# A change to a kernel

A Trainium2 kernel in raw Bass. Each change is traced through the code before it is run; then its result is given, and at the end why.

## The inputs

From the reference program:

~~~python
D_MODEL = 1024
BATCH = 1
SEQ = 256
DEPTH = 2
N_MIXERS = 2
N_SSM_LAYERS = (DEPTH + 1) // 2
N_ATTN_LAYERS = DEPTH // 2
SSM_WIDTH = D_MODEL
SSM_GROUP = 16
SSM_GROUPS = SSM_WIDTH // SSM_GROUP
SSM_STATE = 64
DT_MIN = 1e-3
DT_MAX = 1e-1
HEAD_DIM = 128
N_HEADS = D_MODEL // HEAD_DIM
ATTN_WIDTH = N_HEADS * HEAD_DIM
ROT_DIM = HEAD_DIM // 4
ROPE_THETA = 500000.0
MOBA_BLOCK = 256
MOBA_TOPK = 3
Q_CHUNK = 128
NORM_EPS = 1e-6
MLA_HEADS = 8
MLA_NOPE = 64
MLA_ROPE = 32
MLA_V = 64
MLA_Q_RANK = 256
MLA_KV_RANK = 128
Q_BLOCK = 128
CONV_CH = 512
CONV_WIDTH = 31
RET_HEADS = 4
RET_DK = 128
RET_DV = 256
RET_CHUNK = 128
FFN_HIDDEN = -(-8 * D_MODEL // (3 * 256)) * 256
N_BRANCH = 3
ROPE_BASE = 10000.0
EPS = 1e-6
IN_SPLITS = (MLA_Q_RANK, MLA_KV_RANK, MLA_ROPE, 2 * CONV_CH,
             RET_HEADS * RET_DK, RET_HEADS * RET_DK, RET_HEADS * RET_DV, RET_HEADS * RET_DV,
             N_BRANCH * D_MODEL)
_drawn_inputs = setup_inputs
def setup_inputs(seed=0):
    out = dict(first_inputs(seed))
    for name, value in second_inputs(seed + 1).items():
        if name != "x":
            out[name + "_2"] = value
    return out
def setup_inputs(seed=0):
    import zlib
    import numpy as np
    out = dict(_drawn_inputs(seed))
    spreads = {}
    factors = {'norm_g': 3.538,
     'ssm_a_re': 43.493,
     'ssm_b_glu': 8.0,
     'attn_q_gain': 8.0,
     'attn_k_gain': 8.0,
     'ln_ffn_post_2': 16.783,
     'mla_q_norm_2': 21.819,
     'mla_kv_norm_2': 8.0,
     'conv_ln_g_2': 22.512,
     'conv_ln_b_2': 23.856,
     'ret_gn_g_2': 27.552,
     'ln_mix_post_2': 8.0,
     'ln_ffn_pre_2': 3.658,
     'conv_b_dw_2': 8.0,
     'ret_decay_logits_2': 29.72}
    for name, (base, spread) in spreads.items():
        noise = np.random.default_rng([zlib.crc32(name.encode()), seed]).standard_normal(out[name].shape)
        drawn = base * np.exp(spread * noise) if base else spread * noise
        out[name] = __import__('jax').numpy.asarray(drawn.astype(out[name].dtype))
    for name, factor in factors.items():
        out[name] = (out[name] * factor).astype(out[name].dtype)
    return out
~~~

## The kernel

This version passes the check below. Parts that the changes do not touch are left out, as marked.

~~~python
import math
from contextlib import ExitStack
import numpy as np
import concourse.bass as bass
from concourse import mybir
F32 = mybir.dt.float32
F32R = mybir.dt.float32r
I32 = mybir.dt.int32
ALU = mybir.AluOpType
ACT = mybir.ActivationFunctionType
AX = mybir.AxisListType.X
P = 128
SEQ = 256
TT = SEQ // P
D = 1024
DT = D // P
# ... lines 17 to 21 left out
PARTS = 4
PQ = Q // PARTS
PCOLS = D // PARTS
JB = P // NSUB
GB = GROUPS // PARTS // JB
# ... lines 27 to 37 left out
FCH = 256
FFN_F = HT // 2 - 1
R, R0 = 6, 4
AHEAD = R - 2
SLOT = 1024
WHOLE = 16
# ... lines 44 to 46 left out
def weight_plan():
# ... lines 48 to 52 left out
    add("ssm_in.", 4, 512, DT)
    add("glu.", 2, 512, DT)
    add("ssm_out.", 2, 512, DT)
    for i in ATTN_ORDER:
        chunks.append((f"attn_in.{i}", 512, [(k, 2) for k in range(0, DT, 2)]))
    add("attn_out.", 2, 512, DT)
    for l in range(DEPTH2):
        add(f"L{l}.lat.", 1, QR + KVR + ROPE, DT)
        add(f"L{l}.glu.", 2, 512, DT)
        add(f"L{l}.uq.", 2, 384, QR // P)
        add(f"L{l}.ukv.", 2, 512, KVR // P)
        add(f"L{l}.ret.", 6, 512, DT)
        add(f"L{l}.gate.", 6, 512, DT)
        add(f"L{l}.mla_o.", 2, 512, 4)
        add(f"L{l}.ret_o.", 2, 512, DT)
        add(f"L{l}.conv_o.", 2, 512, 4)
        add(f"L{l}.out.", 2, 512, DT)
        add(f"L{l}.ffn.", HID // FCH, 2 * FCH, DT)
# ... lines 71 to 93 left out
NORMS = ["hn", "h1"] + [f"L{l}.{n}" for l in range(DEPTH2) for n in ("h", "h2")]
# ... lines 95 to 121 left out
def build(nc, stream, consts, x_in, ssm_ab, ssm_ldt, ssm_bc, rows, qk_gain, positions, decay, conv_p, lat_gain, out):
# ... lines 123 to 125 left out
    slots[a:a + DT] = [slots[n] for n in (a, a + 1, b, b + 1, a + 2, b + 2, a + 3, b + 3)]
    a, b = table["attn_out.0"]["first"], table["attn_out.1"]["first"]
    slots[a:a + DT] = [slots[n + k] for k in range(DT // 2) for n in (a, b)]
    for name, c in table.items():
        at = [n for n, x in enumerate(slots) if x["chunk"] == name]
        c["start"], c["end"] = at[0], at[-1] + 1
        c["par"] = 0 if WHOLE // 2 <= c["first"] < WHOLE else c["index"] % 2
    tiled = ["glu.0", "glu.1", "ssm_out.1", "attn_out.0", "attn_out.1"] + [f"L{l}.{n}.1" for l in range(DEPTH2) for n in ("conv_o", "out", "down")]
    tiled = {name: n + 1 for n, name in enumerate(tiled)}
    u_scr = nc.dram_tensor("u_scratch", [PARTS * JB, SEQ, GB * GROUP], F32, kind="Internal").ap()
    y_scr = nc.dram_tensor("y_scratch", [PARTS * JB, SEQ, GB * GROUP], F32, kind="Internal").ap()
    ctx = ExitStack()
    with ctx:
# ... lines 139 to 148 left out
        with ExitStack() as s0:
            c_alt = sb("c_mats_alt", [P, 4, PQ, SUB * GROUP], F32, s0)
            f0 = sb("hn_F", [P, DT, SEQ], F32, s0)
        w_hi = sb("weights_hi", [P, R, SLOT], F32R)
        place = [n % R0 if n < WHOLE else (n - WHOLE) % R for n in range(NS)]
        loads = [place[:n + 1].count(place[n]) for n in range(NS)]
        before = [max((m for m in range(n) if place[m] == place[n]), default=None) for n in range(NS)]
        def low(n, cols):
            return w_lo[:, place[n], cols]
# ... lines 158 to 171 left out
        with ExitStack() as s0:
            toep = sb("toeplitz", [P, 2, SUB, PCOLS], F32, s0)
        f_hi = sb("act_F_hi", [P, DT, SEQ], F32R)
        f_lo = sb("act_F_lo", [P, DT, SEQ], F32R)
        with ExitStack() as s1:
            uT = sb("u_T", [P, TT, D], F32, s1)
            zT = sb("z_T", [P, TT, D], F32, s1)
# ... lines 179 to 189 left out
            col_rows = sb("column_rows", [2 * DT, P], F32, s1)
            cols_F = sb("columns", [P, 2 * DT], F32, s1)
            d_pat = sb("d_pattern", [P, DT, GROUP], F32, s1)
# ... lines 193 to 204 left out
            gelu_w = sb("scan_more", [P, TT, PCOLS], F32, s1)
# ... lines 206 to 208 left out
            yT = hT
# ... lines 210 to 266 left out
        x_in4 = [sem(f"x_in{k}") for k in range(DT // 2)]
# ... lines 268 to 275 left out
        y_hi_made, y_lo_made = sem("y_hi_made"), sem("y_lo_made")
        y_landed = [sem(f"y_landed{k}") for k in range(PARTS)]
# ... lines 278 to 396 left out
        dve_steps = sem("dve_steps")
# ... lines 398 to 405 left out
        def stats_of(name, n):
            if name not in stat_cols:
                stat_cols[name] = (sum(k for _, k in stat_cols.values()), n)
            a = stat_cols[name][0]
            return stat[:, a:a + n]
# ... lines 411 to 464 left out
        halves = [slice(h * (D // 2), (h + 1) * (D // 2)) for h in range(2)]
# ... lines 466 to 472 left out
        def _(pe):
# ... lines 474 to 488 left out
            def wait_turned(n):
                if n > DT // 2:
                    pe.wait_ge(turned_lo, n - DT // 2)
# ... lines 492 to 505 left out
            def hidden_slot(s, par, hi, lo, first, last):
# ... lines 507 to 511 left out
                for kk in range(s["nk"]):
                    k = s["k"] + kk
                    for m in range(w // P):
                        cols = slice(kk * w + m * P, kk * w + (m + 1) * P)
                        wh, wl = w_hi[:, place[pos], cols], low(pos, cols)
# ... lines 517 to 521 left out
            def tile_slot(at, t):
# ... lines 523 to 527 left out
                if t == 0:
                    pe.wait_ge(lo_made, at + 1 - WHOLE)
# ... lines 530 to 532 left out
                for kk in range(s["nk"]):
                    k = k0 + s["k"] + kk
                    wh = w_hi[:, place[at], kk * w:(kk + 1) * w]
                    wl = low(at, slice(kk * w, (kk + 1) * w))
# ... lines 537 to 542 left out
            def run(n):
                nonlocal pos
                for _ in range(n):
# ... lines 546 to 549 left out
                    if pos < WHOLE:
                        i = whole_slot(s, par, first, last)
                    elif ".ffn." in s["chunk"] or s["chunk"] in ("attn_in.6", "attn_in.7"):
                        pe.wait_ge(lo_made, pos + 1 - WHOLE)
# ... lines 554 to 561 left out
            def by_tile(n, before):
                nonlocal pos
                a = pos
                for t in range(TT):
                    for j in range(n):
                        pos = a + j if t else a
                        for step in before.get((t, j), ()):
                            step()
                        name = slots[a + j]["chunk"]
                        i = tile_slot(a + j, t)
                        if t == TT - 1:
                            i.then_inc(slot_used, 1)
                        elif name in tiled and a + j == table[name]["end"] - 1:
                            i.then_inc(first_tile, 1)
                for j in range(n):
                    name = slots[a + j]["chunk"]
                    acc_user[table[name]["par"]] = name
                pos = a + n
# ... lines 580 to 627 left out
            pe.transpose(mixed_bank[0][:, 0:2 * DT], col_rows[:, :], const[0:2 * DT, C_ID:C_ID + 2 * DT]).then_inc(cols_turned, 1)
            mix_user[0] = (cols_copied, 1)
            def turned_x(k):
                turn("hn", k + 2, tiles_of(xT), lambda t, k: (x_in4[k // 2], 16), begin=k)
            turned_x(0)
            for n in range(DT // 2):
# ... lines 634 to 636 left out
                if n + 1 < DT // 2:
# ... lines 638 to 703 left out
            def states_part(qd):
# ... lines 705 to 707 left out
                for n in range(4):
                    for q in (0, 2, 4, 6, 1, 3, 5, 7):
                        for e in range(2):
                            o = turned_bank[e][32 * (q // 2):32 * (q // 2) + 32, (q % 2) * P:(q % 2 + 1) * P]
                            rowsel = slice(64 * e, 64 * e + 64)
                            i = pe.matmul(o, st[rowsel, qd % 2, n // 2, q, :], cm[rowsel, n, q, :], start=False,
                                          stop=(n == 3), skip_group_check=True)
                            if q == PQ - 1 and n == 3:
                                i.then_inc(y_ready, 1)
            def turned_y(part):
                for t in range(TT):
                    pe.wait_ge(y_landed[part], 16 * TT)
                b = mix(f"y{part}", y_lo_made, part + 1)
                for t in range(TT):
                    for kk in range(2):
                        i = pe.transpose(b[:, kk * SEQ + t * P:kk * SEQ + (t + 1) * P],
                                         yT[:, t, (2 * part + kk) * P:(2 * part + kk + 1) * P], ident)
                i.then_inc(mixed, 1)
            def glu_slot(part):
                pe.wait_ge(y_lo_made, part + 1)
                run(1)
            run(2)
            taps(0)
            run(1)
            turned_taps_and_b(0)
            run(1)
            turned_u(0)
            run(1)
            state_terms(0)
            taps(1)
            run(1)
            turned_taps_and_b(1)
            own_steps(0)
            states_part(0)
            turned_u(1)
            run(1)
            state_terms(1)
            taps(2)
            run(1)
            turned_taps_and_b(2)
            own_steps(1)
            states_part(1)
            turned_u(2)
            run(1)
            state_terms(2)
            taps(3)
            run(1)
            turned_taps_and_b(3)
            own_steps(2)
            turned_u(3)
            state_terms(3)
            states_part(2)
            run(2)
            own_steps(3)
            turned_y(0)
            turned_y(1)
            states_part(3)
            glu_slot(0)
            glu_slot(1)
            turned_y(2)
            glu_slot(0)
            glu_slot(1)
            glu_slot(2)
            turned_y(3)
            glu_slot(2)
            def turner(name, src, ready):
                return (lambda t, half: lambda: turn_tile(name, t, half, src, ready),
                        lambda t, half: lambda: tile_ready(name, t, half))
            def norm_turner(name, no):
# ... lines 777 to 784 stand in the diff
                        (1, 0): [have(1, 0)], (1, 2): [have(1, 1)]})
            run(ATTN_AHEAD - 4)
            def heads(tag, n_heads, dk, src_q, src_k, qk, probs, probs_t, base, masked, roped, gap, product):
                for i in range(n_heads + 1):
                    h, done = i - 1, base + i
                    if i < n_heads:
                        pe.wait_ge(*roped(i))
                        b = mix(f"{tag}.qk{i}", qk_copied, done + 1)
                        for n, src in enumerate((src_q, src_k)):
                            for t in range(TT):
                                x = pe.transpose(b[0:dk, (2 * n + t) * P:(2 * n + t + 1) * P], src(t, i), ident)
                        x.then_inc(mixed, 1)
                    gap()
                    if i > 0:
                        pe.wait_ge(probs_scaled, 2 * done)
                        b = mix(f"{tag}.pt{h}", probs_T_copied, done)
                        for qt in range(TT):
                            for kt in range(TT):
                                n = 2 * kt + qt
                                x = pe.transpose(b[:, n * P:(n + 1) * P], probs[:, h % 2, qt, kt * P:(kt + 1) * P], ident)
                        x.then_inc(mixed, 1)
                    if i < n_heads:
                        pe.wait_ge(qk_copied, done + 1)
                        b = mix(f"{tag}.s{i}", *((scores_masked, done + 1) if masked else (probs_made, 2 * done + 2)))
                        for qt in range(TT):
                            x = pe.matmul(b[:, qt * SEQ:(qt + 1) * SEQ], qk[0:dk, i % 2, qt * P:(qt + 1) * P],
                                          qk[0:dk, i % 2, SEQ:2 * SEQ], start=True, stop=True)
                        x.then_inc(mixed, 1)
                    gap()
                    if i > 0:
                        pe.wait_ge(probs_T_copied, done)
                        product(h, lambda kt: probs_t[:, h % 2, kt, :, :].rearrange("p q k -> p (q k)"))
            def attn_gap():
                if slots[pos]["chunk"].startswith("attn_out."):
                    pe.wait_ge(attn_lo, slots[pos]["k"] // 2 + 1)
                run(1)
            def attn_product(h, probs):
                pe.wait_ge(v_copied, 2 * (h // 4) + 2)
                b = mix(f"attn.o{h}", *((outs_copied, h + 1) if h < HEADS - 2 else (attn_rows, h - HEADS // 2 + 2)))
                for kt in range(TT):
                    x = pe.matmul(b[:, 0:SEQ], vT[:, kt, h * HD:(h + 1) * HD], probs(kt), start=(kt == 0), stop=(kt == TT - 1))
                x.then_inc(mixed, 1)
            heads("attn", HEADS, HD, lambda t, h: qT[:, t, h * HD:(h + 1) * HD], lambda t, h: kT[:, t, h * HD:(h + 1) * HD],
                  a_qk, a_p, a_pt, 0, True, lambda h: (attn_qk_roped, 4 * (h // 4) + 4), attn_gap, attn_product)
            go, have = norm_turner("L0.h", 2)
            by_tile(4, {(0, 0): [lambda: pe.wait_ge(attn_lo, HEADS // 2 - 1)], (0, 2): [lambda: pe.wait_ge(attn_lo, HEADS // 2 + 1)],
                        (1, 3): [go(0, 0), go(0, 1)]})
            for l in range(DEPTH2):
                by_tile(4, {(0, 0): [go(0, 0), go(0, 1), have(0, 0)] if l else [have(0, 0)], (0, 2): [have(0, 1)],
                            (0, 3): [go(1, 0), go(1, 1)], (1, 0): [have(1, 0)], (1, 2): [have(1, 1)]})
                run(7)
                turn(f"L{l}.lat", 3, tiles_of(cnT), lambda t, k: (lat_rows, 2 * l + t + 1))
                run(1)
                split_made()
                run(12)
                pe.wait_ge(conv_glu_rows, TT * (l + 1))
                for n in range(2):
                    b = mix(f"L{l}.cin{n}", conv_in, 2 * l + n + 1)
                    for kk in range(2):
                        for t in range(TT):
                            k = 2 * n + kk
                            x = pe.transpose(b[:, kk * SEQ + t * P:kk * SEQ + (t + 1) * P], conv_a[:, t, k * P:(k + 1) * P], ident)
                    x.then_inc(mixed, 1)
                pe.wait_ge(mla_roped, 2 * TT * (l + 1))
# ... lines 849 to 852 left out
                def mla_product(h, probs):
# ... lines 854 to 859 left out
                    both = slice(h - h % 2, h - h % 2 + 2)
# ... lines 861 to 930 left out
                go, have = turner(f"L{l}.merged", lambda t, k: gates[:, 0, t, k * P:(k + 1) * P],
                                  lambda t, half: (merged, 4 * l + 2 * half + t + 1))
                by_tile(2, {(0, 1): [go(0, 0)], (1, 0): [go(1, 0)], (1, 1): [go(0, 1)]})
                by_tile(4, {(0, 0): [have(0, 0)], (0, 2): [have(0, 1), go(1, 1)], (1, 0): [have(1, 0)], (1, 2): [have(1, 1)]})
                by_tile(4, {})
                go, have = norm_turner(f"L{l}.h2", 3 + 2 * l)
                by_tile(4, {(0, 0): [go(0, 0), go(0, 1), have(0, 0)], (0, 2): [have(0, 1)],
                            (0, 3): [go(1, 0), go(1, 1)], (1, 0): [have(1, 0)], (1, 2): [have(1, 1)]})
# ... lines 939 to 951 left out
                by_tile(4, {})
                if l + 1 < DEPTH2:
                    go, have = norm_turner(f"L{l + 1}.h", 4 + 2 * l)
            assert pos == NS, (pos, NS)
        @block.sync
        def _(sp):
# ... lines 958 to 971 left out
            def y_to_rows(qd):
# ... lines 973 to 975 left out
                cols = slice(qd * PCOLS, (qd + 1) * PCOLS)
                for t in range(TT):
                    sp.dma_start(yT[:, t, cols].rearrange("p (j d) -> p j d", j=JB),
                                 y_scr[JB * qd:JB * (qd + 1), t * P:(t + 1) * P, :].rearrange("j p d -> p j d")).then_inc(y_landed[qd], 16)
# ... lines 980 to 982 left out
            for s, d in enumerate(slots):
                n = d["nk"] * d["width"]
                if s < DT // 2:
                    cols = slice(s * 2 * P, (s + 1) * 2 * P)
                    sp.dma_start(xT[:, :, cols], x_in[:, :, cols]).then_inc(x_in4[s], 16)
# ... lines 988 to 991 left out
                if s == DT // 2 + 2:
# ... lines 993 to 997 left out
                else:
                    if s >= WHOLE:
                        sp.wait_ge(c_mats_made, PARTS)
                        sp.wait_ge(c_paired, 2 * PARTS)
# ... lines 1002 to 1009 left out
        def _(act):
            pos = 0
            def make_hi(s):
                n = slots[s]["nk"] * slots[s]["width"]
                if s < WHOLE:
                    return
                act.wait_ge(raw_in[place[s]], 16 * loads[s])
                if s < WHOLE + R:
                    act.wait_ge(slot_used, WHOLE)
# ... lines 1019 to 1048 left out
            def norm_square(name, t, half, ready, value):
                act.wait_ge(ready, value)
                norms_squared()
                a = stats_of(name, 8)
                squares(xT[:, t, halves[half]], a[:, 2 * t + half:2 * t + half + 1], norm_sums, norms_squared.n, D ** -0.5)
            def tile_hi(name, t, half, scale=1.0, ahead=AHEAD):
                n, p = turn_at[f"{name}.{t}.{half}"]
                splits(p + ahead)
                act.wait_ge(turned, n + 1)
                act.activation(f_hi[:, 4 * half:4 * half + 4, t * P:(t + 1) * P],
                               turned_bank[n % 2][:, :].rearrange("p (k t) -> p k t", t=P),
                               ACT.Copy, scale=scale).then_inc(turned_hi, 1)
            def evac(name, tiles=range(TT)):
                l, kind, i = split_name(name)
                cols = slice(i * 512, (i + 1) * 512)
                odd = slice((i % 2) * 512, (i % 2 + 1) * 512)
# ... lines 1065 to 1067 left out
                for t in tiles:
                    b = bank_of(act, name, t)
                    read, value = who[t][0], who[t][1]
                    if kind == "ssm_in." and i < 2:
                        act.wait_ge(norm_roots, 1)
                        act.activation(uT[:, t, cols], b, ACT.Copy, scale=stats_of("hn", 6)[:, 2 + t:3 + t]).then_inc(read, 1)
                        act.wait_ge(read, value)
                        act.dma_start(u_scr[2 * JB * i:2 * JB * (i + 1), t * P:(t + 1) * P, :].rearrange("j p d -> p j d"),
                                      uT[:, t, cols].rearrange("p (j d) -> p j d", d=GB * GROUP)).then_inc(u_stored[i], 16)
                    elif kind == "ssm_in.":
                        act.wait_ge(norm_roots, TT)
                        act.activation(zT[:, t, odd], b, ACT.Tanh, scale=stats_of("hn", 6)[:, 4 + t:5 + t]).then_inc(z_tanh, 1)
# ... lines 1080 to 1088 left out
                    elif kind == "lat.":
                        a = stats_of(f"L{l}.lat", 8)
# ... lines 1091 to 1110 left out
                    elif kind in ("out.", "down."):
                        a = stats_of(f"L{l}.{kind}post", 8)
# ... lines 1113 to 1131 left out
            def gained(k):
                n = turn_at[f"hn.{k // 2}"][0]
# ... lines 1134 to 1155 left out
            for k in range(DT // 2):
                act.wait_ge(x_in4[k], 16)
            a = stats_of("hn", 6)
# ... lines 1159 to 1162 left out
            def pair_c(qd):
                if qd > 0:
                    act.wait_ge(mixed, mix_at[f"ssm{qd - 1}.taps"][0] + 1)
                for e in range(2):
                    rowsel = slice(64 * e, 64 * e + 64)
# ... lines 1168 to 1199 left out
                act.activation(u_by_group[:, :, :, :], u_sub[:, qd % 2, :, :].rearrange("p m (g c) -> p g m c", c=GROUP), ACT.Copy).then_inc(u_ordered, 1)
            def group_u(qd):
                b = mixed_of(f"ssm{qd}.u")
                if qd > 1:
                    act.wait_ge(y_ready, 2 * qd - 2)
                act.activation(u_group_F[:, qd % 2, :, :], b[:, :].rearrange("p (g k) -> p g k", k=P), ACT.Copy).then_inc(u_groups_copied, 1)
            def gelu_square(qd):
                if qd > 0:
                    act.wait_ge(gelu_made, qd)
                for e in range(2):
                    act.wait_ge(y_ready, 2 * qd + e + 1)
                    x = act.activation(gel[:, e, :], turned_bank[e][:, 0:2 * P], ACT.Square, scale=math.sqrt(0.044715))
                x.then_inc(y_squared, 1)
            def gelu_tanh(qd):
                act.wait_ge(gelu_in, qd + 1)
                act.activation(gel[:, :, :], gel[:, :, :], ACT.Tanh, scale=math.sqrt(2.0 / math.pi)).then_inc(gelu_tanh_made, 1)
            def y_hi(part):
                b = mixed_of(f"y{part}")
                act.activation(f_hi[:, 2 * part:2 * part + 2, :], b.rearrange("p (k t) -> p k t", t=SEQ), ACT.Copy,
                               scale=0.5).then_inc(y_hi_made, 1)
            taps(0)
            order_u(0)
            turned_taps_and_b(0)
            group_u(0)
            run(4)
            order_u(1)
            pair_c(1)
            taps(1)
            turned_taps_and_b(1)
            pair_c(2)
            group_u(1)
            gelu_square(0)
            order_u(2)
            taps(2)
            gelu_tanh(0)
            turned_taps_and_b(2)
            evac("ssm_in.2")
            pair_c(3)
            group_u(2)
            gelu_square(1)
            order_u(3)
            gelu_tanh(1)
            taps(3)
            turned_taps_and_b(3)
            group_u(3)
            gelu_square(2)
            gelu_tanh(2)
            pos = WHOLE
            act.wait_ge(y_ready, 2 * (PARTS - 1))
            evac("ssm_in.3")
            splits(WHOLE + 1)
            y_hi(0)
            splits(WHOLE + 2)
            y_hi(1)
            gelu_square(3)
            gelu_tanh(3)
            splits(WHOLE + 3)
            y_hi(2)
            splits(WHOLE + 6)
            y_hi(3)
            splits(WHOLE + DT + 2)
            def glu_tanh_of(i, t):
                act.wait_ge(glu_biased, 2 * t + i + 1)
# ... lines 1263 to 1272 stand in the diff
            run(4)
            act.wait_ge(angles, 2)
            n = RDK + ROPE
            flat = scan_w[:, :, :, :].rearrange("p a q k -> p (a q k)")
            act.activation(flat[:, 2 * n:4 * n], flat[:, 2 * n:4 * n], ACT.Sin).then_inc(sines, 1)
            def normed_tail(name, x_at):
                nonlocal pos
                end = pos + 4
                if name == "h1":
                    for t in range(TT):
                        norm_square(name, t, 0, x_updated, x_at + t + 1)
                    splits(end)
                    norm_square(name, 0, 1, x_updated, x_at + 3)
                else:
                    splits(end)
                    for half in range(2):
                        norm_square(name, 0, half, x_updated, x_at + half + 1)
                splits(end + 2)
                for half in range(2):
                    tile_hi(name, 0, half, ahead=3)
                splits(end + 3)
                if name != "h1":
                    norm_square(name, 1, 0, x_updated, x_at + 3)
                norm_square(name, 1, 1, x_updated, x_at + 4)
                for half in range(2):
                    tile_hi(name, 1, half, ahead=4)
                pos = end
            def post_normed_tail(name, l, kind, no):
                nonlocal pos
                end = pos + table[f"L{l}.{kind}1"]["n"]
                splits(end + 1)
                evac(f"L{l}.{kind}1", [0])
                splits(end + 2)
                x_at = 8 * l + (kind == "down.") * 4
                for half in range(2):
                    norm_square(name, 0, half, x_normed, x_at + half + 1)
                evac(f"L{l}.{kind}1", [1])
                for half in range(2):
                    tile_hi(name, 0, half, ahead=2)
                splits(end + 3)
                for half in range(2):
                    norm_square(name, 1, half, x_normed, x_at + half + 3)
                for half in range(2):
                    tile_hi(name, 1, half, ahead=4)
                pos = end
            normed_tail("h1", 0)
            run(ATTN_AHEAD)
            def heads(tag, n_heads, dk, qk, probs, probs_t, stt, base, masked, gap, extra, out):
                for i in range(n_heads + 1):
                    if i < n_heads:
                        b = take(f"{tag}.qk{i}")
                        act.activation(qk[0:dk, i % 2, :], b[0:dk, :], ACT.Copy).then_inc(qk_copied, 1)
                    if i > 0:
                        h = i - 1
                        act.wait_ge(sums_inverted, base + h + 1)
                        for t in range(TT):
                            act.activation(probs[:, h % 2, t, :], probs[:, h % 2, t, :], ACT.Copy,
                                           scale=stt[:, h % 2, 4 + t:5 + t]).then_inc(probs_scaled, 1)
                    gap(i, 0)
                    if i > 0:
                        b = take(f"{tag}.pt{i - 1}")
                        act.activation(probs_t[:, (i - 1) % 2, :, :, :].rearrange("p a b c -> p (a b c)"), b[:, :],
                                       ACT.Copy).then_inc(probs_T_copied, 1)
                    if i < n_heads:
                        b = take(f"{tag}.s{i}")
                        act.wait_ge(max_found, base + i + 1)
                        for t in range(TT):
                            src, col, scale = ((a_s[:, i % 2, t, :], t, 1.0) if masked else
                                               (b[:, t * SEQ:(t + 1) * SEQ], 6 + t, MQK ** -0.5))
                            act.activation(probs[:, i % 2, t, :], src, ACT.Exp, bias=stt[:, i % 2, col:col + 1], scale=scale,
                                           accum_out=stt[:, i % 2, 2 + t:3 + t]).then_inc(probs_made, 1)
# ... lines 1344 to 1369 left out
            for l in range(DEPTH2):
# ... lines 1371 to 1396 left out
                def mla_out(h):
                    if h % 2:
# ... lines 1399 to 1401 left out
                        for e in range(2):
                            rows = slice(MV * e, MV * (e + 1))
# ... lines 1404 to 1410 left out
                r = stats_of(f"L{l}.ret", 32)
# ... lines 1412 to 1437 left out
                turn_hi(f"L{l}.ro", f_hi, DT, 0.5, begin=4)
# ... lines 1439 to 1441 left out
                for t, half in ((0, 0), (1, 0), (0, 1), (1, 1)):
                    tile_hi(f"L{l}.merged", t, half, 0.5)
# ... lines 1444 to 1462 left out
        def _(dve):
            count = Count()
            pos = 0
            def make_lo(s):
                n = slots[s]["nk"] * slots[s]["width"]
                if s < WHOLE:
                    return
                dve.wait_ge(hi_made, s + 1 - WHOLE)
                dve.tensor_tensor(low(s, slice(0, n)), raw[:, place[s], 0:n], w_hi[:, place[s], 0:n].bitcast(F32),
# ... lines 1472 to 1494 left out
            def stt(o, a, s, b, op0=ALU.mult, op1=ALU.mult):
                return dve.scalar_tensor_tensor(out=o, in0=a, scalar=s, in1=b, op0=op0, op1=op1)
# ... lines 1497 to 1509 left out
            def apply_norm(no, gain, t):
                g = gain_row(dve, gain)
                a = stats_of(NORMS[no], 8)
                dve.wait_ge(norm_roots, 2 * no + t + 1)
                for e in halves:
                    stt(hT[:, t, e], xT[:, t, e], a[:, 6 + t:7 + t], g[:, e]).then_inc(rows_normed, 1)
            def tile_lo(name, t, half, scale=1.0, ahead=AHEAD):
                n, p = turn_at[f"{name}.{t}.{half}"]
                splits(p + ahead)
                dve.wait_ge(turned_hi, highs(n))
                part = (slice(None), slice(4 * half, 4 * half + 4), slice(t * P, (t + 1) * P))
                stt(f_lo[part], turned_bank[n % 2][:, :].rearrange("p (k t) -> p k t", t=P), scale,
                    f_hi[part].bitcast(F32), ALU.mult, ALU.subtract).then_inc(turned_lo, 1)
            def evac(name, tiles=range(TT)):
                l, kind, i = split_name(name)
                cols = slice(i * 512, (i + 1) * 512)
                odd = slice((i % 2) * 512, (i % 2 + 1) * 512)
# ... lines 1527 to 1545 left out
                for t in tiles:
                    b = bank_of(dve, name, t)
                    read = who[t][0]
                    if kind == "ssm_in.":
                        dve.wait_ge(z_tanh, 2 * (i - 2) + t + 1)
                        stt(zT[:, t, odd], zT[:, t, odd], 1.0, b, ALU.add).then_inc(read, 1)
                    elif kind in ("ssm_out.", "attn_out."):
                        tt(xT[:, t, cols], b, xT[:, t, cols], ALU.add).then_inc(read, 1)
                    elif kind == "attn_in.":
                        dve.wait_ge(attn_z_tanh, 2 * (i - 6) + t + 1)
                        stt(z_heads(i, t), z_heads(i, t), 1.0, b, ALU.add).then_inc(read, 1)
                    elif kind == "glu.":
                        dve.wait_ge(conv_tanh_made, 2 * l + t + 1)
                        stt(conv_a[:, t, :], conv_t[:, t, :], 1.0, conv_a[:, t, :], ALU.add).then_inc(conv_glu_rows, 1)
                    elif kind == "ret." and i < 2:
                        ret_rope(l, i, t, b, read)
                    elif kind == "ret.":
                        dve.wait_ge(ret_g_tanh, 4 * l + 2 * (i - 4) + t + 1)
                        stt(ret_g[:, t, odd], ret_g[:, t, odd], 1.0, b, ALU.add).then_inc(read, 1)
                    elif kind == "mla_o.":
                        stt(gates[:, 0, t, cols], gates[:, 0, t, cols], 1.0, b, ALU.add).then_inc(read, 1)
                    elif kind in ("conv_o.", "ret_o."):
                        n = 1 if kind == "conv_o." else 2
                        stt(gates[:, n, t, cols], gates[:, n, t, cols], 1.0, b, ALU.add).then_inc(read, 1)
                        dve.wait_ge(read, who[t][1])
                        x = tt(gates[:, 0, t, cols], gates[:, 0, t, cols], gates[:, n, t, cols], ALU.add)
# ... lines 1572 to 1575 left out
                    elif kind in ("out.", "down."):
                        dve.wait_ge(post_sums, 8 * l + (kind == "down.") * 4 + 2 * i + t + 1)
                        g = gain_row(dve, f"L{l}.mix_post" if kind == "out." else f"L{l}.ffn_post")
                        tt(hT[:, t, cols], b, g[:, cols], ALU.mult).then_inc(read, 1)
                    elif kind == "ffn." and i == 0:
                        part = slice(t * FCH, (t + 1) * FCH)
                        dve.wait_ge(ffn0_tanh, TT * l + t + 1)
                        stt(ffn_t[:, 0, part], ffn_t[:, 0, part], 1.0, b[:, 0:FCH], ALU.add).then_inc(dve_steps, count())
                        dve.wait_ge(dve_steps, count.n)
                        tt(ffn_h[:, 0, part], ffn_t[:, 0, part], b[:, FCH:2 * FCH], ALU.mult).then_inc(read, 1)
                    elif kind == "ffn." and t == 0:
                        dve.wait_ge(ffn_tanh, FFN_F * l + i)
                        stt(ffn_t[:, i % 2, :], ffn_t[:, i % 2, :], 1.0, b, ALU.add).then_inc(read, 1)
# ... lines 1589 to 1596 left out
            def reduced(ang, turns_w, cos_w, sin_w):
                for w, quarter in ((sin_w, 0.0), (cos_w, 0.25)):
# ... lines 1599 to 1602 left out
                    stt(w, turns_w, -PI_A, ang, ALU.mult, ALU.add).then_inc(dve_steps, count())
                    dve.wait_ge(dve_steps, count.n)
                    stt(w, turns_w, -PI_B, w, ALU.mult, ALU.add).then_inc(dve_steps, count())
                    dve.wait_ge(dve_steps, count.n)
                    stt(w, turns_w, -PI_C, w, ALU.mult, ALU.add).then_inc(dve_steps, count())
# ... lines 1608 to 1636 left out
            dve.tensor_copy(cols_F[:, :], mixed_bank[0][:, 0:2 * DT]).then_inc(cols_copied, 1)
# ... lines 1638 to 1647 left out
            tt(d_pat[:, :, :], one_of[:, :].unsqueeze(1).broadcast_to([P, DT, GROUP]),
               cols_F[:, DT:2 * DT].unsqueeze(2).broadcast_to([P, DT, GROUP]), ALU.mult).then_inc(d_pattern_made, 1)
# ... lines 1650 to 1771 left out
                tt(g0, s3_, ec, ALU.mult).then_inc(dve_steps, count())
                tt(g1, s1_, es, ALU.mult).then_inc(dve_steps, count())
                dve.wait_ge(dve_steps, count.n)
                if qd > 1:
                    dve.wait_ge(y_ready, 2 * qd - 2)
                n = NSUB - 1
                tt(st[:, qd % 2, 0, :, 1:], s0[:, :, 0:n], s2__[:, :, 0:n], ALU.subtract).then_inc(dve_steps, count())
                tt(st[:, qd % 2, 1, :, 1:], g0[:, :, 0:n], g1[:, :, 0:n], ALU.add).then_inc(states_made, 1)
            def gelu_sum(qd):
                dve.wait_ge(y_squared, qd + 1)
                for e in range(2):
                    x = stt(gel[:, e, :], gel[:, e, :], 1.0, turned_bank[e][:, 0:2 * P], ALU.add)
                    if e == 0:
                        x.then_inc(dve_steps, count())
                    else:
                        x.then_inc(gelu_in, 1)
            def gelu_product(qd):
                dve.wait_ge(gelu_tanh_made, qd + 1)
                if qd > 0:
                    dve.wait_ge(y_stored, 16 * qd)
                for g in range(GB):
                    half = slice((g // 2) * P, (g // 2 + 1) * P)
                    x = stt(y_sub[:, :, g * GROUP:(g + 1) * GROUP], gel[:, g % 2, half].rearrange("p (l c) -> p l c", c=GROUP), 1.0,
                            turned_bank[g % 2][:, half].rearrange("p (l c) -> p l c", c=GROUP), ALU.add)
                    if g < GB - 1:
                        x.then_inc(dve_steps, count())
                    else:
                        x.then_inc(gelu_made, 1)
            def y_lo(part):
                b = mixed_bank[mix_at[f"y{part}"][0] % 2]
                dve.wait_ge(y_hi_made, part + 1)
                two = slice(2 * part, 2 * part + 2)
                stt(f_lo[:, two, :].rearrange("p k t -> p (k t)"), b[:, :], 0.5,
                    f_hi[:, two, :].rearrange("p k t -> p (k t)").bitcast(F32), ALU.mult, ALU.subtract).then_inc(y_lo_made, 1)
            b_mats(0)
            c_mats(0)
            c_mats(1)
            b_mats(1)
            turns_from(NSUB // 4, (ev[:, 0, :], ev[:, 1, :]), 1)
            turns_from(NSUB // 2, (par[:, 16, :], par[:, 17, :]), 2)
            scan_states(0)
            b_mats(2)
            gelu_sum(0)
            c_mats(2)
            gelu_product(0)
            scan_states(1)
            evac("ssm_in.2")
            b_mats(3)
            gelu_sum(1)
            c_mats(3)
            gelu_product(1)
            scan_states(2)
            scan_states(3)
            gelu_sum(2)
            gelu_product(2)
            evac("ssm_in.3")
            pos = WHOLE
            dve.wait_ge(slot_used, WHOLE)
            dve.wait_ge(c_paired, 2 * PARTS)
            splits(WHOLE + 1)
            y_lo(0)
            splits(WHOLE + 2)
            y_lo(1)
# ... lines 1835 to 1849 stand in the diff
            def glu_gate(i, t):
                dve.wait_ge(glu_tanh, 2 * t + i + 1)
                stt(yT[:, t, halves[i]], glu_part(i, t), 1.0, yT[:, t, halves[i]], ALU.add).then_inc(glu_rows, 1)
            glu_bias(0, 0)
            glu_bias(1, 0)
# ... lines 1855 to 1864 stand in the diff
            pos += DT
            rope_angles()
            run(4)
            rope_tables()
            def normed_tail(name, last, gain):
                nonlocal pos
                no, end = NORMS.index(name), pos + 4
                splits(end)
                for chunk in last:
                    evac(chunk, [0])
                splits(end + 1)
                apply_norm(no, gain, 0)
                for half in range(2):
                    tile_lo(name, 0, half, ahead=3)
                for chunk in last:
                    evac(chunk, [1])
                splits(end + 3)
                apply_norm(no, gain, 1)
                for half in range(2):
                    tile_lo(name, 1, half, ahead=4)
                pos = end
            def residual(l, kind, t):
                a = stats_of(f"L{l}.{kind}post", 8)
                dve.wait_ge(mix_scaled if kind == "out." else ffn_scaled, 4 * l + 3 + t)
                dve.wait_ge(post_roots, 4 * l + (kind == "down.") * 2 + t + 1)
                for e in halves:
                    stt(xT[:, t, e], hT[:, t, e], a[:, 6 + t:7 + t], xT[:, t, e], ALU.mult, ALU.add).then_inc(x_normed, 1)
            def post_normed_tail(name, l, kind, gain):
                nonlocal pos
                last = f"L{l}.{kind}1"
                end = pos + table[last]["n"]
                splits(end + 1)
                evac(last, [0])
                residual(l, kind, 0)
                splits(end + 2)
                if name:
                    no = NORMS.index(name)
                    dve.wait_ge(x_normed, 8 * l + (kind == "down.") * 4 + 2)
                    apply_norm(no, gain, 0)
                evac(last, [1])
                if name:
                    for half in range(2):
                        tile_lo(name, 0, half, ahead=2)
                residual(l, kind, 1)
                if name:
                    splits(end + 3)
                    dve.wait_ge(x_normed, 8 * l + (kind == "down.") * 4 + 4)
                    apply_norm(no, gain, 1)
                    for half in range(2):
                        tile_lo(name, 1, half, ahead=4)
                pos = end
            def qk_sums(i):
                a, e = stats_of(f"qk{i}", 16), QK_NO[i]
                for t in range(TT):
                    dve.wait_ge(squares_made, 2 * e + t + 1)
                    dve.tensor_reduce(a[:, 4 * t:4 * t + 4], sq[:, t, :].rearrange("p (h d) -> p h d", d=HD), AX, ALU.add).then_inc(squares_summed, 1)
            def qk_rows(i):
                part = slice((i % 2) * 512, (i % 2 + 1) * 512)
                return [(qT, kT)[i // 2][:, t, part].rearrange("p (h d) -> p h d", d=HD) for t in range(TT)]
            def qk_norm(i):
                a = stats_of(f"qk{i}", 16)
                dve.wait_ge(qk_roots, QK_NO[i] + 1)
                dve.wait_ge(qk_gain_in, 48)
                v = qk_rows(i)
                for t in range(TT):
                    for h in range(4):
                        n = 8 + 4 * t + h
                        stt(v[t][:, h, :], v[t][:, h, :], a[:, n:n + 1], qkg[:, i // 2, :]).then_inc(dve_steps, count())
# ... lines 1933 to 1950 left out
            def heads(tag, n_heads, stt_, base, masked, gap, extra, out):
                for i in range(n_heads + 1):
                    gap(i, 0)
                    if i < n_heads:
# ... lines 1955 to 1957 left out
                        if masked:
                            src = a_s[:, i % 2, :, :]
                            mask = const[:, C_MASK:C_MASK + TT * SEQ].rearrange("p (t k) -> p t k", t=TT)
                            stt(src, sc, HD ** -0.5, mask, ALU.mult, ALU.add).then_inc(scores_masked, 1)
# ... lines 1962 to 1977 left out
            def attn_lo_of(a, n, made):
                dve.wait_ge(attn_hi, made)
                flat = [x[:, a:a + n, :].rearrange("p h q -> p (h q)") for x in (f_lo, gF, f_hi)]
                stt(flat[0], flat[1], 0.5, flat[2].bitcast(F32), ALU.mult, ALU.subtract).then_inc(attn_lo, 1)
            def gate_pair(k):
                dve.wait_ge(outs_copied, 2 * k + 2)
                dve.wait_ge(attn_z_silu, k + 1)
                part = gF[:, 2 * k:2 * k + 2, :].rearrange("p h q -> p (h q)")
                tt(part, part, szF[:, 2 * k:2 * k + 2, :].rearrange("p h q -> p (h q)"), ALU.mult).then_inc(attn_rows, 1)
# ... lines 1987 to 2009 left out
            def log_decays():
# ... lines 2011 to 2026 left out
                for k in range(19, 1, -2):
                    stt(p_, p_, 1.0 / k, s2_, ALU.add, ALU.mult).then_inc(dve_steps, count())
                    dve.wait_ge(dve_steps, count.n)
                stt(p_, p_, 1.0, s_, ALU.add, ALU.mult).then_inc(dve_steps, count())
                ts(e_, lgw[:, 5, :], 0.0, None, ALU.min).then_inc(dve_steps, count())
                dve.wait_ge(dve_steps, count.n)
                stt(lg[:, :], p_, -2.0, e_, ALU.mult, ALU.add).then_inc(dve_steps, count())
            def latent(l):
                a = stats_of(f"L{l}.lat", 8)
                dve.wait_ge(lat_roots, l + 1)
                dve.wait_ge(layer_params_in, 48 * (l + 1))
                for t in range(TT):
                    stt(cnT[:, t, 0:QR], cT[:, t, 0:QR], a[:, 4 + t:5 + t], latp[:, 0:QR]).then_inc(dve_steps, count())
                    stt(cnT[:, t, QR:QR + KVR], cT[:, t, QR:QR + KVR], a[:, 6 + t:7 + t], latp[:, QR:QR + KVR]).then_inc(lat_rows, 1)
# ... lines 2041 to 2086 left out
            for l in range(DEPTH2):
# ... lines 2088 to 2094 left out
                def decay_arguments():
# ... lines 2096 to 2099 left out
                    for h in range(RH):
                        c = 8 * l + h + RH
                        stt(r_d[:, h, 0, 0:P], const[:, C_DB:C_DB + P], lg[:, c:c + 1], r_d[:, h, 0, 0:P], ALU.mult,
                            ALU.add).then_inc(decay_args, 1)
                def taps(a, b):
                    dve.wait_ge(conv_in, 2 * (l + 1))
                    for n in range(a, b):
                        for k in range(4):
# ... lines 2108 to 2110 left out
                            else:
                                dve.wait_ge(dve_steps, count.n - 3)
                                i = stt(conv_sum[:, k, :], x, cfp[:, k, n:n + 1], conv_sum[:, k, :], ALU.mult, ALU.add)
# ... lines 2114 to 2129 left out
                def mla_out(h):
                    if h % 2:
# ... lines 2132 to 2134 left out
                        for e in range(2):
                            rows = slice(MV * e, MV * (e + 1))
# ... lines 2137 to 2143 left out
                a = stats_of(f"L{l}.conv", 6)
# ... lines 2145 to 2155 left out
                r = stats_of(f"L{l}.ret", 32)
# ... lines 2157 to 2165 left out
                for h in range(RH):
                    dve.wait_ge(decays_made, RH * l + h + 1)
                    b = take(f"L{l}.rs{h}")
                    stt(r_s[:, h % 2, :, :].rearrange("p t k -> p (t k)"), b[:, :], RDK ** -0.5,
# ... lines 2170 to 2176 left out
                for h2 in range(2):
                    e = slice(h2 * 2 * RDV, (h2 + 1) * 2 * RDV)
# ... lines 2179 to 2184 left out
                turn_lo(f"L{l}.ro", f_hi, f_lo, DT, 0.5, begin=4)
                dve.wait_ge(conv_out_tanh, l + 1)
                flat = conv_sum[:, :, :].rearrange("p k t -> p (k t)")
                stt(flat, junk[:, :], 1.0, flat, ALU.add).then_inc(conv_silu, 1)
                dve.wait_ge(conv_hi, l + 1)
                stt(cf_lo[:, :, :].rearrange("p k t -> p (k t)"), flat, 0.5,
                    cf_hi[:, :, :].rearrange("p k t -> p (k t)").bitcast(F32), ALU.mult, ALU.subtract).then_inc(conv_split, 1)
                run(10)
                tile_lo(f"L{l}.merged", 0, 0, 0.5)
                evac(f"L{l}.conv_o.1", [0])
                tile_lo(f"L{l}.merged", 1, 0, 0.5)
                tile_lo(f"L{l}.merged", 0, 1, 0.5)
                evac(f"L{l}.conv_o.1", [1])
                tile_lo(f"L{l}.merged", 1, 1, 0.5)
# ... lines 2199 to 2201 left out
                for c in range(HT // 2 + 1):
                    if c < HT // 2:
                        run(4)
                    if c > 0:
                        dve.wait_ge(hid_hi, HT // 2 * l + c)
                        hid = ffn_h[:, (c - 1) % 2, :] if c > 1 else mixed_bank[mix_at[f"L{l}.f0"][0] % 2][:, :]
                        stt(h2_lo[:, 2 * c - 2:2 * c, :].rearrange("p k t -> p (k t)"), hid, 0.5,
# ... lines 2209 to 2213 left out
        def _(pool):
# ... lines 2215 to 2231 left out
            def root_of_norm(no, t, sums):
                pool.wait_ge(norm_sums, TT + 4 * (no - 1) + sums)
                root_of_sums(stats_of(NORMS[no], 8), t, norm_roots)
            for n in range(2):
                pool.dma_start(col_rows[n * DT:(n + 1) * DT, :], rows[n, :].rearrange("(k p) -> k p", p=P)).then_inc(col_rows_in, 16)
# ... lines 2237 to 2270 left out
gel[:, 0, :], gel[:, 1, :]))
# ... lines 2272 to 2277 left out
                if n == 2:
                    a = stats_of("hn", 6)
# ... lines 2280 to 2287 left out
            a = stats_of("hn", 6)
# ... lines 2289 to 2299 left out
            for i, n in QK_NO.items():
                pool.wait_ge(squares_summed, 2 * n + 2)
                a = stats_of(f"qk{i}", 16)
                roots(a[:, 8:16], a[:, 0:8], HD, qk_roots)
            load_gain(5)
            for l in range(DEPTH2):
# ... lines 2306 to 2312 left out
                a = stats_of(f"L{l}.lat", 8)
# ... lines 2314 to 2321 left out
                a = stats_of(f"L{l}.conv", 6)
                pool.wait_ge(conv_stats, 2 * (l + 1))
                roots(a[:, 4:6], a[:, 0:4].rearrange("p (t m) -> p m t", m=2)[:, 1], 1.0, conv_roots)
                r = stats_of(f"L{l}.ret", 32)
# ... lines 2326 to 2336 left out
                for kind in ("out.", "down."):
                    a = stats_of(f"L{l}.{kind}post", 8)
# ... lines 2339 to 2350 left out
def lay_out(inputs):
    a = {k: np.asarray(v) for k, v in inputs.items()}
    table, slots, total = weight_plan()
    def weights(name):
# ... lines 2355 to 2357 left out
        c = slice(512 * i, 512 * (i + 1))
# ... lines 2359 to 2374 left out
        if base == "ffn.":
            f = slice(FCH * i, FCH * (i + 1))
# ... lines 2377 to 2424 left out
~~~

## The check

Each version is built for the chip and then run in the instruction-level simulator with its race detector on. The run must end, and the outputs must be finite and agree with the reference within bounds. A version can fail by a data race, a semaphore race, a deadlock, NaN or inf, wrong values, a read of memory that it has not written, or a refusal by the build. The simulator fills memory that was never written with NaN and refuses most reads of bytes that still belong to an earlier tile. The race detector takes semaphore waits and drains, with what follows from them, as order. Queue order serves between TensorE's matmuls and transposes, except in the row-tile case below; on another engine it does not order a compute instruction's write after an earlier compute instruction's read, whatever the distance. It also counts as data races, when nothing orders them, two engines on one PSUM bank and 32-partition quadrant, reads included; two matmuls from different row tiles of one tiling mode into one bank and quadrant; and two Pool instructions in which different Q7 cores both read or both write the same 16 partitions, the cores being counted from each operand's start partition. A wait on an engine's compute instruction covers its earlier compute instructions. Most reads of SBUF or PSUM bytes last written under another tensor's name are refused, padding included.

## Change 1, to the kernel above

~~~diff
--- before.py
+++ after.py
@@ -777,8 +777,8 @@
                 return turner(name, tiles_of(hT), lambda t, half: (rows_normed, normed(no, t, half)))
             go, have = turner("yg", tiles_of(yT), lambda t, half: (glu_rows, 2 * t + half + 1))
             by_tile(2, {(0, 0): [lambda: pe.wait_ge(y_lo_made, PARTS)], (1, 1): [go(0, 0)]})
-            by_tile(4, {(0, 0): [go(0, 1), have(0, 0)], (0, 1): [go(1, 0)], (0, 2): [have(0, 1)], (0, 3): [go(1, 1)],
-                        (1, 0): [have(1, 0)], (1, 2): [have(1, 1)]})
+            by_tile(4, {(0, 0): [go(0, 1), have(0, 0)], (0, 1): [go(1, 0)], (0, 2): [have(0, 1)],
+                        (1, 0): [have(1, 0), go(1, 1)], (1, 2): [have(1, 1)]})
             go, have = norm_turner("h1", 1)
             by_tile(4, {(1, 3): [go(0, 0), go(0, 1)]})
             by_tile(4, {(0, 0): [have(0, 0)], (0, 2): [have(0, 1)], (0, 3): [go(1, 0), go(1, 1)],
@@ -1263,10 +1263,10 @@
                 act.activation(glu_part(i, t), glu_part(i, t), ACT.Tanh, scale=0.5).then_inc(glu_tanh, 1)
             glu_tanh_of(0, 0)
             glu_tanh_of(1, 0)
+            tile_hi("yg", 0, 0, 0.125, 3)
             glu_tanh_of(0, 1)
-            tile_hi("yg", 0, 0, 0.125, 3)
+            tile_hi("yg", 0, 1, 0.125, 2)
             glu_tanh_of(1, 1)
-            tile_hi("yg", 0, 1, 0.125, 2)
             tile_hi("yg", 1, 0, 0.125, 3)
             tile_hi("yg", 1, 1, 0.125, 4)
             pos += DT
@@ -1835,15 +1835,21 @@
             gelu_sum(3)
             gelu_product(3)
             splits(WHOLE + 3)
+            def y_gated(part):
+                dve.wait_ge(y_landed[part], 16 * TT)
+                dve.wait_ge(y_hi_made, part + 1)
+                a = stats_of("hn", 6)
+                cols = slice(part * PCOLS, (part + 1) * PCOLS)
+                for t in range(TT):
+                    stt(yT[:, t, cols], zT[:, t, cols], a[:, 2 + t:3 + t], yT[:, t, cols]).then_inc(dve_steps, count())
+            y_gated(0)
             y_lo(2)
+            y_gated(1)
             splits(WHOLE + 6)
+            y_gated(2)
             y_lo(3)
-            splits(WHOLE + DT)
-            for k in range(PARTS):
-                dve.wait_ge(y_landed[k], 16 * TT)
-            a = stats_of("hn", 6)
-            for t in range(TT):
-                stt(yT[:, t, :], zT[:, t, :], a[:, 2 + t:3 + t], yT[:, t, :]).then_inc(dve_steps, count())
+            y_gated(3)
+            splits(WHOLE + DT + 1)
             dve.wait_ge(dve_steps, count.n)
             def glu_bias(i, t):
                 tt(glu_part(i, t), bank_of(dve, f"glu.{i}", t), gain_row(dve, "b_glu")[:, halves[i]], ALU.add).then_inc(glu_biased, 1)
@@ -1855,10 +1861,12 @@
             glu_gate(0, 0)
             glu_gate(1, 0)
             glu_bias(0, 1)
-            tile_lo("yg", 0, 0, 0.125, 3)
+            tile_lo("yg", 0, 0, 0.125, 2)
             glu_gate(0, 1)
+            splits(WHOLE + DT + 2)
+            tile_lo("yg", 0, 1, 0.125, 2)
+            splits(WHOLE + DT + 3)
             glu_bias(1, 1)
-            tile_lo("yg", 0, 1, 0.125, 2)
             glu_gate(1, 1)
             tile_lo("yg", 1, 0, 0.125, 3)
             tile_lo("yg", 1, 1, 0.125, 4)
~~~

### Trace

1. The diff, hunk by hunk.
 - PE hunk: the `by_tile(4, ...)` for ssm_out.0 moves `go(1, 1)` from `(0, 3)` to `(1, 0)`, behind `have(1, 0)`. It touches the turned banks, `turned`, and the recorded turn position.
 - ACT hunk: `tile_hi("yg", 0, 0, 0.125, 3)` now precedes `glu_tanh_of(0, 1)`, and `tile_hi("yg", 0, 1, 0.125, 2)` precedes `glu_tanh_of(1, 1)`. It touches `f_hi`, `turned_hi`, `glu_tanh`, and the place of `splits`.
 - DVE hunk A: the gating of `yT` by `zT` is cut into `y_gated(part)`, each waiting on `y_landed[part]` and `y_hi_made`. `splits(WHOLE + DT)` becomes `splits(WHOLE + DT + 1)`.
 - DVE hunk B: `tile_lo("yg", 0, 0)` goes from ahead 3 to 2; `splits(WHOLE + DT + 2)` and `splits(WHOLE + DT + 3)` are added; `tile_lo("yg", 0, 1)` moves before `glu_bias(1, 1)`.

2. Numbers. `WHOLE` = 16 and `DT` = 8. Each glu chunk has 4 slots of nk 2, so glu takes slots 16..23 and ssm_out.0 takes 24..27. PE runs six `glu_slot` calls (16..21), then `by_tile(2)` on 22, 23, then `by_tile(4)` on 24..27. In `by_tile`, `pos = a + j if t else a`, so `go(0, 0)` at `(1, 1)` is called with pos 22 + 1 = 23, `go(0, 1)` and `go(1, 0)` with 24, and `go(1, 1)` with 24 in both its old and new places.

3. Is the position in `turn_at` really that pos? The body of `turn_tile` is left out. A cross-check is available in `normed_tail("h1")`: there `end` = 32, and `go(0, 0)` is called at `(1, 3)` of slots 28..31, so pos is 31. `tile_hi(..., ahead=3)` gives 34, which is exactly the `splits(end + 2)` placed before it. The reading fits, so yg.0.0 has p = 23.

4. PE hunk: does slot 27's t = 0 work, now done without `go(1, 1)`, need something only made later? Slot 27 needs its lo, made by `splits(28)` at the head of `tile_hi` and `tile_lo` of (1, 1). Both splits stand before those calls wait on `turned` or `turned_hi`, so the move by itself makes no cycle.

5. `y_gated`: is `yT` overwritten while PE still transposes it? `turned_y(part)` reads columns `(2 * part + kk) * P`, which are the 256 columns of `part`. Its last transpose increments `mixed`, ACT's `y_hi(part)` follows, and `dve.wait_ge(y_hi_made, part + 1)` covers them. The landing DMAs are covered by `dve.wait_ge(y_landed[part], 16 * TT)`.

6. `y_gated` reads `zT`, whose second half DVE itself wrote in `evac("ssm_in.3")`. The Trainium skill's VectorE page says the pipeline drain does not make a same-engine read after write safe, so a wait is needed. `gelu_product(3)` runs first, with `dve.wait_ge(gelu_tanh_made, qd + 1)` = 4. ACT's fourth tanh waits `gelu_in` 4, from DVE's `gelu_sum(3)`, issued after that evac. The chain covers the write. The statistics columns were covered when ACT waited `norm_roots` ahead of `z_tanh`.

7. Can `y_gated` stall? Part 0 needs `y_hi_made` 1, which ACT reaches before `gelu_square(3)`. Part 2 needs 3, which the following `y_lo(2)` needed just before. Part 3 needs 4, as `y_lo(3)` does. Its landing data comes from `gelu_product(3)`, already issued. The results are awaited by `dve.wait_ge(dve_steps, count.n)` before any `glu_gate` reads `yT`.

8. ACT before the glu tail: the last call is `splits(WHOLE + DT + 2)` = `splits(26)`. The body is left out, but ACT and DVE use the same arguments for the same stages (`WHOLE + 1`, `WHOLE + 2`, and so on), so an argument n means the same set of slots on both. Taking n as exclusive, ACT has hi up to slot 25.

9. ACT's new order, with its splits:
 - `glu_tanh_of(0, 0)` and `glu_tanh_of(1, 0)`.
 - `tile_hi` 0,0: `splits(23 + 3)` = 26, nothing new.
 - `glu_tanh_of(0, 1)`, waiting `glu_biased` 3.
 - `tile_hi` 0,1: `splits(24 + 2)` = 26, nothing new.
 - `glu_tanh_of(1, 1)`, waiting `glu_biased` 2 + 1 + 1 = 4.
 - `tile_hi` 1,0: `splits(24 + 3)` = 27. Only here is slot 26's hi made.

10. DVE's new order:
 - `splits(25)`, then `glu_bias` 0,0 and 1,0, and gates 0,0 and 1,0 (`glu_rows` 2).
 - `glu_bias(0, 1)`: `glu_biased` 3.
 - `tile_lo` 0,0: `splits(25)`, then it waits for ACT's `tile_hi` 0,0, which needs only `go(0, 0)` and `glu_rows` 1. It completes.
 - `glu_gate(0, 1)`: `glu_tanh` 3, met.
 - `splits(26)`: slot 25 needs `hi_made` 10, met.
 - `tile_lo` 0,1: PE issues `go(0, 1)` at `(0, 0)` with `glu_rows` 2 there; ACT's `tile_hi` 0,1 follows. It completes.
 - `splits(WHOLE + DT + 3)` = `splits(27)`: slot 26, so `dve.wait_ge(hi_made, s + 1 - WHOLE)` = 11.
 - `glu_bias(1, 1)`: would bring `glu_biased` to 4.

11. Who brings `hi_made` to 11? Only ACT's slot 26, behind `glu_tanh_of(1, 1)`. That call is held by `act.wait_ge(glu_biased, 2 * t + i + 1)` at 4. `glu_biased` is 3, and its fourth increment is `glu_bias(1, 1)`, queued on DVE behind the wait for `hi_made` 11. Each queue is in order, so ACT waits for DVE and DVE for ACT.

12. Could another reading open the cycle? If n were inclusive, both sides shift by one slot: ACT has up to 26 and DVE wants 27, with the same result. It would open only if yg.0.0 had p = 24, so that `tile_hi` 0,0 gave 27; step 3 speaks against that. The old order agrees: DVE asked no more than 26 before `glu_bias(1, 1)`, which matches ACT's 26.

13. PE in the meantime: at `(0, 2)` it needs slot 26's lo and stops too. SP's loads cannot help, since ACT has not issued the split. No race or wrong value is met earlier in the printed lines. The forecast is a hang on every schedule, at `splits(WHOLE + DT + 3)` on DVE against `glu_tanh_of(1, 1)` on ACT.

Verdict before the run: it deadlocks (chance of passing: 5 in 100).

### Result

The version deadlocked.

~~~text
DeadlockException: Deadlock detected!
simulate(): machine quiescent with 41 timeline(s) still parked — deadlock:
  core 0 I-1038: parked on SemWait { wait: SyncWait { sync_type: semaphore, id: 129, ant_name: Some("weights_lo_made"), wait_mode: sem_ge_imm, wait_value: Some(11), wait_reg: None }, receive_overhead_ns: 29 }
  core 0 I-11069: parked on SemWait { wait: SyncWait { sync_type: semaphore, id: 128, ant_name: Some("weights_hi_made"), wait_mode: sem_ge_imm, wait_value: Some(11), wait_reg: None }, receive_overhead_ns: 7 }
  core 0 I-13647: parked on SemWait { wait: SyncWait { sync_type: semaphore, id: 169, ant_name: Some("glu_biased"), wait_mode: sem_ge_imm, wait_value: Some(4), wait_reg: None }, receive_overhead_ns: 8 }
~~~

## Trying a fix

Step 11 found this cycle: `weights_hi_made` 11 is DVE's wait at `splits(WHOLE + DT + 3)`, and ACT waits for `glu_biased` 4 at `glu_tanh_of(1, 1)` (the printed line for that value, numbered behind DVE's, is Pool's wait for it); `weights_lo_made` 11 is PE's. ACT must split slot 26 before that tanh, which keeps DVE's earlier split.

~~~diff
--- before.py
+++ after.py
@@ -1266,5 +1266,5 @@
             tile_hi("yg", 0, 0, 0.125, 3)
             glu_tanh_of(0, 1)
-            tile_hi("yg", 0, 1, 0.125, 2)
+            tile_hi("yg", 0, 1, 0.125, 3)
             glu_tanh_of(1, 1)
             tile_hi("yg", 1, 0, 0.125, 3)
~~~

With p = 24, ACT now calls `splits(27)` before `glu_tanh_of(1, 1)`, so `hi_made` reaches 11 and DVE goes on to `glu_bias(1, 1)`. Slot 26 takes the place of slot 20, which PE has finished before `by_tile(2)`, so the earlier split should not wait on the glu tail. Slot 27 still follows on both engines through 24 + 4 = 28. The remaining risk is a left-out wait, or a race in `y_gated` that the deadlock hid. Chance of passing: 84 in 100.

The patched version passed the check.

The pass bears out the cycle and the reading p = 24 for `yg.0.1`, which had rested on the left-out `turn_tile`: a smaller p would not reach slot 26, and the earlier deadlock rules out a larger one, since 25 + 2 = 27 would have split it before the tanh. The patched version was not run on a chip. It cures the fault and keeps every moved line; `tile_hi` 0,1 now stands behind the split of slot 26. By the code, moving DVE's `splits(WHOLE + DT + 3)` below `glu_bias(1, 1)` would also open the cycle, at the cost of that earlier split (not run).

## Why change 1 failed

The rule comes from the code: two in-order queues, each waiting for an increment queued behind the other's wait. In the kernel before the change, DVE asked no further than slot 25 before `glu_bias(1, 1)`, so ACT's slot 26 could stay behind the tanh. The PSUM page of the Trainium skill calls the ScalarE and VectorE queues strict FIFO, so a chip would hang too (not run).

The trace in hindsight. The forecast was right. Steps 10 and 11 decided it, and step 13 named PE's stop. Recounting finds a slip in step 12: "It would open only if yg.0.0 had p = 24" is too narrow, since p = 25 for yg.0.1 would also open it, 25 + 2 = 27 standing before `glu_tanh_of(1, 1)`. Steps 3 and 8 rested on the left-out bodies of `turn_tile` and `splits`; the parked value 11 confirms the exclusive count, as an inclusive one would park at 12. The patched version keeps the hunks of steps 4 to 7 and passed the check, so it met none of the races and stalls that those steps rule out; the failing run stopped before slot 27 of step 4.

To carry over. When a wait, or a call that contains one, is added or moved ahead of a producer on an in-order queue, compute the semaphore value it waits for and check that the increment to that value does not itself depend, directly or through other queues, on that same producer.
